# A change to a kernel

A Trainium2 kernel in Tile for eight cores. Each change is traced through the code before it is run; then its result is given, and at the end why.

## The inputs

From the reference program:

~~~python
D_MODEL = 1024
BATCH = 1
SEQ = 512
DEPTH = 2
LRU_WIDTH = D_MODEL // 2
LRU_BLOCKS = 8
LRU_BLOCK = LRU_WIDTH // LRU_BLOCKS
CONV_WIDTH = 4
LRU_C = 8.0
RET_HEADS = 8
RET_DIM = 64
RET_WIDTH = RET_HEADS * RET_DIM
RET_CHUNK = 128
RET_THETA = 10000.0
AB_IN = 2 * LRU_WIDTH + 4 * RET_WIDTH
AB_OUT = LRU_WIDTH + RET_WIDTH
NSA_HEADS = 16
NSA_KV_GROUPS = 4
NSA_HEAD_DIM = 64
NSA_REP = NSA_HEADS // NSA_KV_GROUPS
KV_WIDTH = NSA_KV_GROUPS * NSA_HEAD_DIM
CMP_LEN = 32
CMP_STRIDE = 16
SLC_LEN = 64
SLC_TOPK = 16
WINDOW = 512
NSA_QBLOCK = 32
ROPE_THETA = 500000.0
ROT_DIM = NSA_HEAD_DIM // 4
NSA_IN = NSA_HEADS * NSA_HEAD_DIM + 6 * KV_WIDTH + 3 * NSA_HEADS
FFN_HIDDEN = ((8 * D_MODEL // 3 + 255) // 256) * 256
EPS = 1e-6
NEG = -1e30
BIG = 1e30
N_EVEN = (DEPTH + 1) // 2
N_ODD = DEPTH // 2
kernel_name = 'hybrid_rglru_retention_nsa'
~~~

The reference program's inputs, by name, type and shape, before any split over the cores:

~~~text
x: bfloat16 [1, 512, 1024]
attn_norm: bfloat16 [2, 1024]
ab_w_in: bfloat16 [1, 1024, 3072]
conv_w: bfloat16 [1, 4, 512]
conv_b: bfloat16 [1, 512]
gate_a_w: bfloat16 [1, 8, 64, 64]
gate_a_b: bfloat16 [1, 512]
gate_x_w: bfloat16 [1, 8, 64, 64]
gate_x_b: bfloat16 [1, 512]
lru_lambda: bfloat16 [1, 512]
ab_w_out: bfloat16 [1, 1024, 1024]
nsa_w_in: bfloat16 [1, 1024, 2608]
cmp_pe_k: bfloat16 [1, 32, 64]
cmp_k_w1: bfloat16 [1, 2048, 64]
cmp_k_w2: bfloat16 [1, 64, 64]
cmp_pe_v: bfloat16 [1, 32, 64]
cmp_v_w1: bfloat16 [1, 2048, 64]
cmp_v_w2: bfloat16 [1, 64, 64]
nsa_w_out: bfloat16 [1, 1024, 1024]
ffn_norm: bfloat16 [2, 1024]
ffn_w1: bfloat16 [2, 1024, 2816]
ffn_w3: bfloat16 [2, 1024, 2816]
ffn_w2: bfloat16 [2, 2816, 1024]
final_norm: bfloat16 [1024]
~~~

## The kernel

This version passes the check below. Parts that the changes do not touch are left out, as marked.

~~~python
import math
import numpy as np
import ml_dtypes
import concourse.bass as bass
from concourse import mybir
BF = mybir.dt.bfloat16
F32 = mybir.dt.float32
AF = mybir.ActivationFunctionType
OP = mybir.AluOpType
AX = mybir.AxisListType
GROUP = [list(range(8))]
EPS = 1e-6
# ... lines 13 to 29 left out
def _tables():
# ... lines 31 to 67 left out
    q31 = np.ones((128, 1))
# ... lines 69 to 78 left out
    for h in range(8):
        lg = math.log1p(-(2.0 ** (-5.0 - h)))
# ... lines 81 to 83 left out
def kernel(tc, ins, outs):
# ... lines 85 to 90 left out
    def gate(dma, after):
        tc.add_manual_dep(dma.ins, after.ins.name,
                          mybir.DependencyInfo(mybir.DependencyClass.Sync, mybir.DependencyReason.DATA),
                          reason="pace weight loads")
    from contextlib import ExitStack
    with ExitStack() as st:
        W = st.enter_context(tc.sbuf_pool(name="weights", bufs=1))
        T = st.enter_context(tc.sbuf_pool(name="work", bufs=1))
# ... lines 99 to 105 stand in the diff
        nc.scalar.dma_start(out=gain_r[0:16], in_=ins["attn_norm"].rearrange("l (k p) -> (l k) p", p=128))
        big = W.tile([128, nbig], BF, name="big")
        nc.sync.dma_start(out=big[:, 0:128], in_=big_d[:, 0:128])
        nab = cols["rperm"][0] + 128
        def tab(n):
            o, w = cols[n]
            return big[:, o:o + w]
        ident = tab("ident")
        small = W.tile([128, 16], BF, name="small")
# ... lines 115 to 127 stand in the diff
        for i in range(4):
            load_wab(i)
        nc.scalar.dma_start(out=small[0:64, 0:4], in_=ins["conv_w"][0].rearrange("k c -> c k"), allow_slow_non_contiguous=True)
        nc.scalar.dma_start(out=small[0:64, 4:5], in_=ins["conv_b"].rearrange("o c -> c o"), allow_slow_non_contiguous=True)
        nc.sync.dma_start(out=gw[0:64, 64:128], in_=ins["gate_a_w"][0, 0])
        nc.sync.dma_start(out=gw[0:64, 0:64], in_=ins["gate_x_w"][0, 0])
        nc.sync.dma_start(out=small[64:128, 5:6], in_=ins["gate_a_b"].rearrange("o c -> c o"), allow_slow_non_contiguous=True)
        nc.sync.dma_start(out=small[0:64, 5:6], in_=ins["gate_x_b"].rearrange("o c -> c o"), allow_slow_non_contiguous=True)
        def load_late():
            r = [load_wab(5), load_wab(4)]
            r.append(nc.sync.dma_start(out=big[:, 128:nab], in_=big_d[:, 128:nab]))
            r.append(nc.sync.dma_start(out=dec[:], in_=dec_d[bass.ds(pid * 128, 128), :]))
            nc.sync.dma_start(out=gain_r[16:32], in_=ins["ffn_norm"].rearrange("l (k p) -> (l k) p", p=128))
            nc.sync.dma_start(out=gain_r[32:40], in_=ins["final_norm"].rearrange("(k p) -> k p", p=128))
            nc.sync.dma_start(out=pe_r[:, 0:64], in_=ins["cmp_pe_k"][0])
            nc.sync.dma_start(out=pe_r[:, 64:128], in_=ins["cmp_pe_v"][0])
            return r
        ones = W.tile([128, 128], BF, name="ones")
        nc.vector.memset(ones[:], 1.0)
        avg = W.tile([128, 128], BF, name="avg")
        nc.vector.memset(avg[:], 1.0 / 1024)
        ones_f = W.tile([128, 1], F32, name="ones_f")
        nc.vector.memset(ones_f[:], 1.0)
        eps = W.tile([128, 1], F32, name="eps")
        nc.vector.memset(eps[:], EPS)
        avgf = W.tile([128, 1], F32, name="avgf")
        nc.vector.memset(avgf[:], 1.0 / 128)
        avg64 = W.tile([128, 128], BF, name="avg64")
        nc.vector.memset(avg64[:], 1.0 / 64)
        wos, w1, w3 = {}, {}, {}
        w2 = W.tile([128, 8, 3, 1024], BF, name="w2")
        w2s = [w2, w2]
# ... lines 160 to 165 stand in the diff
        hid2 = W.tile([128, 8, 64], BF, name="hid2")
        nc.gpsimd.memset(hid2[:], 0.0)
        def load_wo():
            r = []
            wo = wos[0] = W.tile([128, 8, 1024], BF, tag="wo", name="wo")
            for q in range(4):
                for half in range(2):
                    r.append(nc.sync.dma_start(
                        out=wo[half * 64:half * 64 + 64, 2 * q:2 * q + 2],
                        in_=ins["ab_w_out"][0, half * 512 + q * 128:half * 512 + q * 128 + 128, :].rearrange("(r p) n -> p r n", p=64)))
            return r
        def load_w13(l):
            w1[l] = W.tile([128, 8, 352], BF, tag="w1", name="w1")
            w3[l] = W.tile([128, 8, 352], BF, tag="w3", name="w3")
            return [nc.sync.dma_start(out=w[l][:, 4 * h:4 * h + 4], in_=ins[n][l, 512 * h:512 * h + 512].rearrange("(k p) f -> p k f", p=128))
                    for h in range(2) for w, n in ((w1, "ffn_w1"), (w3, "ffn_w3"))]
        def load_w2(l, j, lo=0, hi=8):
            kk = 96 if j == 2 else 128
            return [nc.sync.dma_start(out=w2s[l][0:kk, c, j], in_=ins["ffn_w2"][l, c * 352 + j * 128:c * 352 + j * 128 + kk, :]) for c in range(lo, hi)]
# ... lines 185 to 187 left out
        def load_wn(js):
            r = []
            g64 = (pid // 2) * 64
            for i, j in ((128, 2), (192, 4), (256, 0), (320, 1), (384, 3), (448, 5)):
                if i in js:
                    r.append(nc.sync.dma_start(out=wn[:, :, i:i + 64], in_=re_n(src_n[:, bass.ds(g64 + (1024 + j * 256), 64)])))
            return r
        def load_wq():
            return [nc.sync.dma_start(out=wn[:, :, 0:128], in_=re_n(src_n[:, bass.ds(pid * 128, 128)])),
                    nc.sync.dma_start(out=wn[:, :, 512:518], in_=re_n(src_n[:, bass.ds(pid * 6 + 2560, 6)]), allow_slow_non_contiguous=True)]
        def load_ntab():
            return [nc.sync.dma_start(out=big[:, nab:], in_=big_d[:, nab:])]
        def load_cmp():
            r = []
            for h in range(2):
                r.append(nc.sync.dma_start(out=c1[0:64, 16 * h:16 * h + 16, 0:64], in_=ins["cmp_k_w1"][0, 1024 * h:1024 * h + 1024].rearrange("(l d) e -> d l e", d=64)))
                r.append(nc.sync.dma_start(out=c1[64:128, 16 * h:16 * h + 16, 64:128], in_=ins["cmp_v_w1"][0, 1024 * h:1024 * h + 1024].rearrange("(l d) e -> d l e", d=64)))
            r.append(nc.sync.dma_start(out=c2k[0:64, 0:64], in_=ins["cmp_k_w2"][0]))
            r.append(nc.sync.dma_start(out=c2v[64:128, :], in_=ins["cmp_v_w2"][0]))
            return r
        def load_wno():
            wno = wos[1] = W.tile([128, 8, 1024], BF, tag="wo", name="wno")
            return [nc.sync.dma_start(out=wno[:, 2 * i:2 * i + 2], in_=ins["nsa_w_out"][0, 256 * i:256 * i + 256].rearrange("(r p) n -> p r n", p=128)) for i in range(4)]
        def paced(mm, load):
            for d in load():
                gate(d, mm)
        def prime(func):
            d = T2.tile([1, 1], F32, tag="prime", name="prime")
            nc.scalar.activation(d[:], ones_f[0:1], func)
# ... lines 217 to 228 stand in the diff
            with tc.collective(replica_groups=GROUP, shared_outs=[hall[0][:], hall[1][:], rall[:]], sems=3) as cc:
                ps = P.tile([128, 64], F32, tag="nrm", bufs=1, name="nrm")
                incs = []
                sqs = []
                for hf in range(2):
                    a, b = 4 * hf, 4 * hf + 4
                    O = produce(hf)
                    if gi == 0:
                        nc.vector.tensor_copy(hT[:, a:b], O[:])
# ... lines 238 to 257 stand in the diff
        def hk(hall, k):
            return hall[k // 4][:, k % 4]
        def tok_scale(P, rall, tag):
            ps = P.tile([128, 4], F32, tag=tag, bufs=1, name="ptok")
            for b in range(4):
                nc.tensor.matmul(ps[:, b:b + 1], rall[:, b * 128:b * 128 + 128], avgf[:], start=True, stop=True)
            rt = T.tile([128, 4], F32, tag="rt", bufs=2, name="rt")
            nc.vector.tensor_copy(rt[:], ps[:])
            return rt
        def alltoall(dst, src):
            with tc.collective(replica_groups=GROUP, shared_outs=[dst[:]], sems=1) as cc:
                (recv,) = cc.sems
                inc = cc.remote_dma_broadcast_einops(dst[:], src[:], remote_sem=recv, rearrange="R p S f -> S p R f")
                cc.wait_inc(recv, inc, acquire=[dst[:]])
        def ffn(P, l, hall, rall, pace={}):
# ... lines 273 to 275 left out
            with tc.collective(replica_groups=GROUP, shared_outs=[t[:] for t in hrs], sems=3) as cc:
                AB = {}
                def mms(j, m, ks):
                    if j not in AB:
                        AB[j] = (P.tile([128, 512], F32, tag="A", bufs=2, name="A"), P.tile([128, 512], F32, tag="B", bufs=2, name="B"))
# ... lines 281 to 288 stand in the diff
                for j, m in chunks:
                    mms(j, m, range(4, 8) if j < 2 else range(8))
                    A, B = AB[j]
                    s1 = T2.tile([128, 512], F32, tag="s1", name="s1")
                    nc.vector.tensor_tensor(s1[0:m], A[0:m, :], rall[0:m], OP.mult)
                    s2 = T2.tile([128, 512], F32, tag="silu", name="silu")
# ... lines 295 to 301 stand in the diff
                    cc.wait_inc(cc.sems[j], incs[j], acquire=[hrs[j][:]])
            O = [P.tile([128, 4, 64], F32, tag=f"O{i}", bufs=1, name=f"O{i}") for i in range(2)]
            def mm2(j, kk, ms):
                for m in ms:
# ... lines 306 to 313 stand in the diff
                    mm2(1, 128, range(8))
                mm2(2, 96, range(4 * hf, 4 * hf + 4))
                return O[hf]
            return produce
        def out_proj(P, recv, w, load=None):
            O = [P.tile([128, 4, 64], F32, tag=f"O{i}", bufs=1, name=f"O{i}") for i in range(2)]
            def produce(hf):
                for m in range(4 * hf, 4 * hf + 4):
                    for c in range(8):
                        mm = nc.tensor.matmul(O[hf][:, m % 4], w[:, c, m * 128:m * 128 + 128], recv[:, c, :], start=(c == 0), stop=(c == 7))
                        if m == 0 and c == 0 and load:
                            paced(mm, load)
                return O[hf]
            return produce
        prime(AF.Sqrt)
        with tc.psum_pool(name="p0", bufs=1) as P:
            gp = P.tile([128, 40], BF, name="gp")
            nc.tensor.transpose(gp[:, 0:16], gain_r[0:16], ident[0:16, 0:16])
            nc.vector.tensor_copy(gT[:, 0:16], gp[:, 0:16])
            def produce(hf):
                xT = P.tile([128, 4, 64], BF, name=f"xT{hf}")
# ... lines 335 to 349 stand in the diff
        prime(AF.Exp)
        nc.vector.tensor_scalar(sp, nlam, 0.0, None, OP.max)
        nc.vector.tensor_tensor(sp, sp, l1, OP.add)
# ... lines 353 to 368 stand in the diff
            xyp = B.tile([128, 516], BF, name="xyp")
            nc.gpsimd.memset(xyp[:, 0:3], 0.0)
            xc = B.tile([128, 512], BF, name="xc")
            nc.gpsimd.memset(xc[:], 0.0)
            cr = B.tile([128, 512], F32, name="cr")
            nc.vector.tensor_tensor(cr[:], tab("rcos"), rall, OP.mult)
            sr = B.tile([128, 512], F32, name="sr")
            nc.gpsimd.tensor_tensor(sr[:], tab("rsin"), rall, OP.mult)
            pA = P.tile([128, 512], F32, name="pA")
            pB = P.tile([128, 512], F32, name="pB")
            pC = P.tile([128, 512], F32, name="pC")
            pV = P.tile([128, 4, 64], F32, name="pV")
# ... lines 381 to 388 stand in the diff
            pD = P.tile([128, 512], F32, tag="s2", name="pD")
            for k in range(4):
                nc.tensor.matmul(pD[:], dg[:, k], xyp[:, k:k + 512], start=(k == 0), stop=(k == 3))
            nc.scalar.activation(xc[0:64], pD[0:64, :], AF.Identity, bias=sf[0:64, 4:5])
# ... lines 393 to 396 left out
            rt = tok_scale(P, rall, "s0")
            for b in range(4):
                for k in range(8):
                    nc.tensor.matmul(pV[:, b], hk(hall, k)[:, 2 * b:2 * b + 2, :].rearrange("p a t -> p (a t)"), wv[:, k], start=(k == 0), stop=(k == 7))
            vb = B.tile([128, 4, 64], BF, name="vb")
            nc.vector.tensor_tensor(vb[:], pV[:], rt[:].unsqueeze(2).to_broadcast([128, 4, 64]), OP.mult)
            pG = P.tile([128, 512], F32, tag="s2", name="pG")
            nc.tensor.matmul(pG[:], gw[:], xc[:], start=True, stop=True)
            th = B.tile([128, 512], F32, name="th")
            nc.scalar.activation(th[:], pG[:], AF.Tanh, bias=hb, scale=0.5)
# ... lines 407 to 444 left out
            nc.vector.tensor_reduce(gv[:], osq[:], AX.X, OP.add)
            nc.scalar.activation(gv[:], gv[:], AF.Sqrt, bias=eps[:], scale=1.0 / 64)
            prime(AF.Gelu_apprx_tanh)
            gel = B.tile([64, 512], BF, name="gel")
            nc.scalar.activation(gel[:], xyp[64:128, 3:515], AF.Gelu_apprx_tanh)
            prime(AF.Sqrt)
            nc.vector.reciprocal(gv[:], gv[:])
            on = B.tile([128, 4, 64], BF, name="on")
            nc.vector.tensor_tensor(on[:], pO[:], gv[:].unsqueeze(2).to_broadcast([128, 4, 64]), OP.mult)
            pT = P.tile([64, 512], BF, tag="s2", name="pT")
            for b in range(4):
                nc.tensor.transpose(pT[:, b * 128:b * 128 + 128], on[:, b], ident)
            nc.vector.scalar_tensor_tensor(n1[:], aa[:], 1.0, n1[:], OP.add, OP.mult)
            nc.vector.tensor_tensor(ix[:], ix[:], n1[:], OP.mult)
            hh = B.tile([64, 512], F32, name="hh")
            nc.vector.tensor_tensor_scan(hh[:], aa[:], ix[:], 0.0, OP.mult, OP.add)
            ab = B.tile([128, 8, 64], BF, name="ab")
            sg = thg
# ... lines 463 to 659 stand in the diff
            pF = P.tile([128, 4, 128], BF, tag="A", bufs=2, name="pF")
            for hf in range(2):
                a, b = 4 * hf, 4 * hf + 4
                O = prod(hf)
                nc.vector.tensor_tensor(hT[:, a:b], hT[:, a:b], O[:], OP.add)
                sq = T.tile([128, 4, 64], BF, tag=f"sq{hf}", name=f"sq{hf}")
                nc.scalar.activation(sq[:], hT[:, a:b], AF.Square)
                hg = T.tile([128, 4, 64], BF, tag=f"hb{hf}", name=f"hb{hf}")
                nc.vector.tensor_tensor(hg[:], hT[:, a:b], gT[:, 32 + a:32 + b].unsqueeze(2).to_broadcast([128, 4, 64]), OP.mult)
                for k in range(4):
                    nc.tensor.transpose(pF[hf * 64:hf * 64 + 64, k], hg[:, k], ident)
                for t in range(2):
                    for k in range(4):
                        nc.tensor.matmul(ps[t * 64:t * 64 + 64], sq[:, k], avg[:, 0:1], start=(hf == 0 and k == 0), stop=(hf == 1 and k == 3), skip_group_check=True)
            rstd = T.tile([128, 1], F32, name="rstdf")
            nc.scalar.activation(rstd[:], ps[:], AF.Sqrt, bias=eps[:])
            nc.vector.reciprocal(rstd[:], rstd[:])
# ... lines 677 to 679 left out
            with tc.collective(replica_groups=GROUP, shared_outs=[oall[:]], sems=1) as cc:
                (recv,) = cc.sems
                inc = cc.remote_dma_broadcast_einops(oall[:], of[:], remote_sem=recv, repeat="R p f -> S p R f")
                cc.wait_inc(recv, inc, acquire=[oall[:]])
            for hf in range(2):
                eng = nc.sync if hf == 0 else nc.scalar
                eng.dma_start(out=out[0, :, hf * 512:hf * 512 + 512].rearrange("(r t) c -> t r c", t=64),
                              in_=oall[hf * 64:hf * 64 + 64])
~~~

## The check

Each version is built for the chip and then run in the instruction-level simulator with its race detector on. The run must end, and the outputs must be finite and agree with the reference within bounds. A version can fail by a data race, a semaphore race, a deadlock, NaN or inf, wrong values, a read of memory that it has not written, or a refusal by the build. The simulator fills memory that was never written with NaN and refuses most reads of bytes that still belong to an earlier tile. Tile gives a tile its slot at its first write; tiles of one tag take their slots in the order in which the code first writes them, while other ready work may be reordered; a deadlock over slots is found when the kernel is built. The race detector takes semaphore waits and drains, with what follows from them, as order. Queue order serves between TensorE's matmuls and transposes, except in the row-tile case below; on another engine it does not order a compute instruction's write after an earlier compute instruction's read, whatever the distance. It also counts as data races, when nothing orders them, two engines on one PSUM bank and 32-partition quadrant, reads included; two matmuls from different row tiles of one tiling mode into one bank and quadrant; and two Pool instructions in which different Q7 cores both read or both write the same 16 partitions, the cores being counted from each operand's start partition. A wait on an engine's compute instruction covers its earlier compute instructions. Most reads of SBUF or PSUM bytes last written under another tensor's name are refused, padding included.

## Change 1, to the kernel above

~~~diff
--- before.py
+++ after.py
@@ -99,7 +99,6 @@
         T2 = st.enter_context(tc.sbuf_pool(name="work2", bufs=2))
         st.enter_context(tc.manual_schedule(engines={mybir.EngineType.Activation, mybir.EngineType.SP}))
         pid = nc.sync.partition_id()
-        pid2 = nc.scalar.partition_id()
         xm = T.tile([64, 1024], BF, name="xm")
         nc.sync.dma_start(out=xm[:], in_=ins["x"][0])
         gain_r = W.tile([40, 128], BF, name="gain_r")
@@ -115,13 +114,15 @@
         nc.vector.memset(small[:], 0.0)
         gw = W.tile([128, 128], BF, name="gw")
         nc.vector.memset(gw[:], 0.0)
+        zero = W.tile([128, 512], BF, name="zero")
+        nc.vector.memset(zero[:], 0.0)
         nc.scalar.dma_start(out=small[64:128, 6:7], in_=ins["lru_lambda"].rearrange("o c -> c o"), allow_slow_non_contiguous=True)
         wab = W.tile([128, 8, 384], BF, name="wab")
         dec = W.tile([128, 512], BF, name="dec")
         pe_r = W.tile([32, 128], BF, name="pe_r")
         order = [1, 0, 2, 3, 5, 4]
         def load_wab(i):
-            eng, p_ = ((nc.sync, pid), (nc.scalar, pid2))[i % 2]
+            eng, p_ = nc.sync, pid
             return eng.dma_start(
                 out=wab[:, :, i * 64:(i + 1) * 64],
                 in_=ins["ab_w_in"][0, :, bass.ds(p_ * 64 + order[i] * 512, 64)].rearrange("(k p) c -> p k c", p=128))
@@ -160,6 +161,7 @@
         wn = W.tile([128, 8, 518], BF, name="wn")
         c1 = W.tile([128, 32, 128], BF, name="c1")
         c2k = W.tile([128, 128], BF, name="c2k")
+        nc.vector.memset(c1[:], 0.0)
         nc.vector.memset(c2k[:], 0.0)
         c2v = W.tile([128, 64], BF, name="c2v")
         nc.vector.memset(c2v[:], 0.0)
@@ -217,12 +219,32 @@
         def load_wno():
             wno = wos[1] = W.tile([128, 8, 1024], BF, tag="wo", name="wno")
             return [nc.sync.dma_start(out=wno[:, 4 * i:4 * i + 4], in_=ins["nsa_w_out"][0, 512 * i:512 * i + 512].rearrange("(r p) n -> p r n", p=128)) for i in range(2)]
+        qq = W.tile([128, 2, 512], BF, name="qq")
+        kk = W.tile([128, 2, 512], BF, name="kk")
+        kvc = W.tile([128, 512], BF, name="kvc")
+        va = W.tile([128, 4, 2, 65], BF, name="va")
+        kcp = W.tile([128, 128], BF, name="kcp")
+        ge = W.tile([128, 128], BF, name="ge")
+        vca = W.tile([128, 65], BF, name="vca")
+        gt = W.tile([128, 4, 6], F32, name="gt")
+        for t in (qq, kk):
+            nc.gpsimd.memset(t[64:128], 0.0)
+        nc.gpsimd.memset(kcp[:], 0.0)
+        nc.gpsimd.memset(ge[:], 0.0)
+        nc.gpsimd.memset(vca[:], 0.0)
+        nc.gpsimd.memset(vca[0:31, 64:65], 1.0)
+        nc.gpsimd.memset(va[:], 1.0)
         hT = T.tile([128, 8, 64], F32, name="hT")
         gT = W.tile([128, 40], F32, name="gT")
         def bcast_t(ap):
             return ap.unsqueeze(2).to_broadcast([128, 8, 64])
         def bcast_k(ap):
             return ap.unsqueeze(1).to_broadcast([128, 8, 64])
+        last = {}
+        def warm(P, n):
+            ps = P.tile([128, 512], F32, tag="warm", bufs=1, name="warm")
+            for i in range(n):
+                nc.tensor.matmul(ps[:], ident, zero[:], start=True, stop=True)
         def gather(P, gi, produce, late=None):
             hall = [T.tile([128, 4, 8, 64], BF, tag=f"hall{i}", bufs=2, name=f"hall{i}") for i in range(2)]
             rall = T.tile([128, 8, 64], F32, tag="rall", bufs=2, name="rall")
@@ -238,20 +260,22 @@
                     else:
                         nc.vector.tensor_tensor(hT[:, a:b], hT[:, a:b], O[:], OP.add)
                     hb = T.tile([128, 4, 64], BF, tag=f"hb{hf}", name=f"hb{hf}")
-                    mul = nc.vector.tensor_tensor(hb[:], hT[:, a:b], gT[:, gi * 8 + a:gi * 8 + b].unsqueeze(2).to_broadcast([128, 4, 64]), OP.mult)
+                    nc.vector.tensor_tensor(hb[:], hT[:, a:b], gT[:, gi * 8 + a:gi * 8 + b].unsqueeze(2).to_broadcast([128, 4, 64]), OP.mult)
                     incs.append(cc.remote_dma_broadcast_einops(hall[hf][:], hb[:], remote_sem=cc.sems[hf], repeat="R p k f -> S p k R f"))
                     sq = T.tile([128, 4, 64], BF, tag=f"sq{hf}", name=f"sq{hf}")
                     nc.scalar.activation(sq[:], hT[:, a:b], AF.Square)
                     sqs.append(sq)
-                if late:
-                    paced(mul, late)
                 for k in range(8):
                     nc.tensor.matmul(ps[:], avg[:], sqs[k // 4][:, k % 4], start=(k == 0), stop=(k == 7))
                 std = T.tile([128, 64], F32, tag="std", name="std")
                 nc.scalar.activation(std[:], ps[:], AF.Sqrt, bias=eps[:])
                 rstd = T.tile([128, 64], F32, tag="rstd", name="rstd")
-                nc.vector.reciprocal(rstd[:], std[:])
+                rec = nc.vector.reciprocal(rstd[:], std[:])
+                if late:
+                    paced(rec, late)
+                last["rec"] = rec
                 incs.append(cc.remote_dma_broadcast_einops(rall[:], rstd[:], remote_sem=cc.sems[2], repeat="R p f -> S p R f"))
+                warm(P, 5)
                 for i, t in enumerate((hall[0], hall[1], rall)):
                     cc.wait_inc(cc.sems[i], incs[i], acquire=[t[:]])
             return hall, rall[:].rearrange("p a b -> p (a b)")
@@ -281,8 +305,6 @@
                     for ps, w in zip(AB[j], (w1[l], w3[l])):
                         for k in ks:
                             mm = nc.tensor.matmul(ps[0:m, :], w[:, k, j * 128:j * 128 + m], hk(hall, k), start=(k == 0), stop=(k == 7))
-                            if k == 4 and ps is AB[j][0] and ("up", j) in pace:
-                                paced(mm, pace["up", j])
                 mms(0, 128, range(4))
                 mms(1, 128, range(4))
                 incs = []
@@ -295,7 +317,9 @@
                     nc.scalar.activation(s2[0:m], s1[0:m], AF.Silu)
                     nc.vector.tensor_tensor(s2[0:m], s2[0:m], rall[0:m], OP.mult)
                     hid = hid2 if j == 2 else T.tile([128, 8, 64], BF, tag=f"hid{j}", name=f"hid{j}")
-                    nc.vector.tensor_tensor(hid[0:m].rearrange("p s t -> p (s t)"), s2[0:m], B[0:m, :], OP.mult)
+                    op = nc.vector.tensor_tensor(hid[0:m].rearrange("p s t -> p (s t)"), s2[0:m], B[0:m, :], OP.mult)
+                    if ("hid", j) in pace:
+                        paced(op, pace["hid", j])
                     incs.append(cc.remote_dma_broadcast_einops(hrs[j][:], hid[:], remote_sem=cc.sems[j], rearrange="R p S f -> S p R f"))
                 prime(AF.Sqrt)
                 for j in range(3):
@@ -306,8 +330,6 @@
                     for c in range(8):
                         mm = nc.tensor.matmul(O[m // 4][:, m % 4], w2s[l][0:kk, c, j, m * 128:m * 128 + 128], hrs[j][0:kk, c],
                                               start=(j == 0 and c == 0 and m % 4 == 0), stop=(j == 2 and c == 7), skip_group_check=True)
-                        if m == 0 and c == 0 and ("down", j) in pace:
-                            paced(mm, pace["down", j])
             def produce(hf):
                 if hf == 0:
                     mm2(0, 128, range(8))
@@ -335,15 +357,12 @@
                 for k in range(4):
                     nc.tensor.transpose(xT[:, k], xm[:, (4 * hf + k) * 128:(4 * hf + k) * 128 + 128], ident[0:64, 0:64])
                 return xT
-            hall, rall = gather(P, 0, produce, load_late)
-            gp2 = P.tile([128, 40], BF, name="gp2")
-            nc.tensor.transpose(gp2[:], gain_r[:], ident[0:40, 0:40])
-            nc.vector.tensor_copy(gT[:, 16:40], gp2[:, 16:40])
+            hall, rall = gather(P, 0, produce, lambda: load_late() + load_wo() + load_w13(0) + load_w2(0, 0))
         sm = W.tile([128, 12], F32, name="sm")
         lam = slice(64, 128)
         nlam, alam, e1, l1, sp, cneg, cpos = (sm[lam, i:i + 1] for i in range(7))
         hb = sm[:, 7:8]
-        nc.vector.tensor_scalar(nlam, small[lam, 6:7], -1.0, None, OP.mult)
+        first = nc.vector.tensor_scalar(nlam, small[lam, 6:7], -1.0, None, OP.mult)
         nc.vector.tensor_tensor(alam, nlam, small[lam, 6:7], OP.min)
         nc.scalar.activation(e1, alam, AF.Exp)
         nc.scalar.activation(l1, e1, AF.Ln, bias=1.0)
@@ -353,16 +372,17 @@
         nc.vector.tensor_scalar(cneg, sp, -4.0, None, OP.mult)
         nc.vector.tensor_scalar(cpos, sp, 2.0, None, OP.mult)
         sf = W.tile([128, 16], F32, name="sf")
-        nc.vector.tensor_copy(sf[:], small[:])
+        second = nc.vector.tensor_copy(sf[:], small[:])
         dg = W.tile([128, 4, 128], BF, name="dg")
         for k in range(4):
             nc.vector.tensor_scalar(dg[:, k], ident, sf[:, k:k + 1], None, OP.mult)
         wvm = W.tile([128, 8], F32, name="wvm")
-        nc.vector.tensor_reduce(wvm[:], wab[:, :, 320:384], AX.X, OP.add)
+        third = nc.vector.tensor_reduce(wvm[:], wab[:, :, 320:384], AX.X, OP.add)
         nc.vector.tensor_scalar(wvm[:], wvm[:], 1.0 / 64, None, OP.mult)
+        for i in (first, second, third):
+            gate(i, last["rec"])
         wv = W.tile([128, 8, 64], BF, name="wv")
         nc.vector.tensor_tensor(wv[:], wab[:, :, 320:384], wvm[:].unsqueeze(2).to_broadcast([128, 8, 64]), OP.subtract)
-        nc.gpsimd.memset(c1[:], 0.0)
         nc.vector.tensor_scalar(hb, sf[:, 5:6], 0.5, None, OP.mult)
         abr = T.tile([128, 8, 64], BF, tag="rcv", name="rcv")
         with tc.psum_pool(name="pab", bufs=1) as P, tc.sbuf_pool(name="ab", bufs=1) as B:
@@ -381,8 +401,6 @@
             def proj(i, ps):
                 for k in range(8):
                     mm = nc.tensor.matmul(ps[:], wab[:, k, i * 128:i * 128 + 128], hk(hall, k), start=(k == 0), stop=(k == 7))
-                    if i == 0 and k == 4:
-                        paced(mm, lambda: load_wo() + load_w13(0) + load_w2(0, 0))
             proj(0, pA)
             nc.vector.tensor_tensor(xyp[:, 3:515], pA[:], rall, OP.mult)
             proj(1, pB)
@@ -463,197 +481,169 @@
             nc.gpsimd.tensor_scalar(sg[:], thg[:], 0.5, 0.5, OP.mult, OP.add)
             nc.gpsimd.tensor_tensor(sg[:], sg[:], gs[:], OP.mult)
             nc.vector.tensor_tensor(ab[64:128].rearrange("p a b -> p (a b)"), pT[:], sg[:], OP.mult)
-            nc.vector.tensor_tensor(ab[0:64].rearrange("p a b -> p (a b)"), hh[:], gel[:], OP.mult)
+            fin = nc.vector.tensor_tensor(ab[0:64].rearrange("p a b -> p (a b)"), hh[:], gel[:], OP.mult)
+            paced(fin, lambda: load_w2(0, 1, 0, 4))
             alltoall(abr, ab)
+            gp2 = P.tile([128, 40], BF, tag="s0", name="gp2")
+            nc.tensor.transpose(gp2[:], gain_r[:], ident[0:40, 0:40])
+            nc.vector.tensor_copy(gT[:, 16:40], gp2[:, 16:40])
         with tc.psum_pool(name="po0", bufs=1) as P:
-            hall, rall = gather(P, 2, out_proj(P, abr, wos[0], lambda: load_w2(0, 1, 0, 4)))
+            hall, rall = gather(P, 2, out_proj(P, abr, wos[0]), lambda: load_w2(0, 1, 4, 8) + load_w2(0, 2))
         with tc.psum_pool(name="ffn0", bufs=1) as P:
-            prod = ffn(P, 0, hall, rall, {
-                ("up", 0): lambda: load_w2(0, 1, 4, 8) + load_w2(0, 2, 0, 2),
-                ("up", 2): lambda: load_w2(0, 2, 2, 5),
-                ("down", 0): lambda: load_w2(0, 2, 5, 8) + load_wq(),
-                ("down", 1): lambda: load_wn((128, 192)) + load_ntab(),
-            })
-            hall, rall = gather(P, 1, prod)
+            prod = ffn(P, 0, hall, rall, {("hid", 1): lambda: load_wq() + load_wn((128, 192)) + load_ntab() + load_wn((256, 320)) + load_cmp()})
+            hall, rall = gather(P, 1, prod, lambda: load_wn((384, 448)) + load_wno() + load_w13(1) + load_w2(1, 0) + load_w2(1, 1, 0, 4))
             prime(AF.Exp)
         orc = T.tile([128, 8, 64], BF, tag="rcv", name="rcv")
         with tc.sbuf_pool(name="nsa", bufs=1) as B:
-            qq = B.tile([128, 2, 512], BF, name="qq")
-            kk = B.tile([128, 2, 512], BF, name="kk")
-            kvc = B.tile([128, 512], BF, name="kvc")
-            va = B.tile([128, 4, 2, 65], BF, name="va")
-            kcp = B.tile([128, 128], BF, name="kcp")
-            ge = B.tile([128, 128], BF, name="ge")
-            vca = B.tile([128, 65], BF, name="vca")
-            gt = B.tile([128, 4, 6], F32, name="gt")
-            for t in (qq, kk):
-                nc.gpsimd.memset(t[64:128], 0.0)
-            nc.gpsimd.memset(kcp[:], 0.0)
-            nc.gpsimd.memset(ge[:], 0.0)
-            nc.gpsimd.memset(vca[:], 0.0)
-            nc.gpsimd.memset(vca[0:31, 64:65], 1.0)
-            nc.gpsimd.memset(va[:], 1.0)
-            with tc.psum_pool(name="pn1", bufs=1) as P:
+            with tc.psum_pool(name="pn", bufs=1) as P:
+                def bank(n):
+                    return P.tile([128, 512], F32, tag="m", bufs=4, name=n)
                 cr = B.tile([128, 512], F32, name="ncr")
                 nc.vector.tensor_tensor(cr[:], tab("ncos"), rall, OP.mult)
                 sr = B.tile([128, 512], F32, name="nsr")
                 nc.gpsimd.tensor_tensor(sr[:], tab("nsin"), rall, OP.mult)
-                pKV = P.tile([128, 512], F32, name="pKV")
-                pQ = P.tile([128, 512], F32, name="pQ")
-                pK = P.tile([128, 512], F32, name="pK")
+                pKV, pQ, pK, pCb = (bank(n) for n in ("pKV", "pQ", "pK", "pCb"))
                 for ks in (range(4), range(4, 8)):
-                    for ps, c in ((pQ, 0), (pK, 128)):
+                    for ps, c in ((pKV, 256), (pQ, 0), (pK, 128)):
                         for k in ks:
-                            mm = nc.tensor.matmul(ps[:], wn[:, k, c:c + 128], hk(hall, k), start=(k == 0), stop=(k == 7))
-                            if c == 0 and k == 4:
-                                paced(mm, lambda: load_wn((384, 448)) + load_wn((256, 320)) + load_cmp() + load_wno() + load_w13(1) + load_w2(1, 0) + load_w2(1, 1) + load_w2(1, 2))
-                for src, dst, sc in ((pQ, qq, 0.125), (pK, kk, 1.0)):
+                            nc.tensor.matmul(ps[:], wn[:, k, c:c + 128], hk(hall, k), start=(k == 0), stop=(k == 7))
+                pT = P.tile([128, 32], BF, tag="ST", bufs=2, name="pT")
+                nc.tensor.transpose(pT[:], pe_r[:], ident[0:32, 0:32])
+                peT = B.tile([128, 32], BF, name="peT")
+                nc.vector.tensor_copy(peT[:], pT[:])
+                nc.vector.tensor_tensor(kvc[:], pKV[:], rall, OP.mult)
+                pBias = P.tile([128, 1], F32, tag="ST", bufs=2, name="pBias")
+                for l in range(32):
+                    nc.tensor.matmul(pBias[:], c1[:, l], peT[:, l:l + 1], start=(l == 0), stop=(l == 31))
+                def rot(src, dst, sc):
                     a1 = B.tile([128, 512], BF, tag="a1", bufs=2, name="a1")
                     a2 = B.tile([128, 512], BF, tag="a2", bufs=2, name="a2")
                     nc.vector.tensor_tensor(a1[:], src[:], cr[:], OP.mult)
                     nc.vector.tensor_tensor(a2[:], src[:], sr[:], OP.mult)
                     for h in range(2):
-                        pp = P.tile([128, 512], F32, tag="rp", bufs=2, name="rp")
+                        pp = P.tile([128, 512], F32, tag="ST", bufs=2, name="rp")
                         nc.tensor.matmul(pp[0:64, :], ident[:, h * 64:h * 64 + 64], a1[:], start=True, stop=False)
                         nc.tensor.matmul(pp[0:64, :], tab("nperm")[:, h * 64:h * 64 + 64], a2[:], start=False, stop=True)
                         nc.scalar.activation(dst[0:64, h], pp[0:64, :], AF.Copy, scale=sc)
-                rt = tok_scale(P, rall, "x1")
+                rot(pQ, qq, 0.125)
+                pCm = pCb[:, 0:31]
+                for l in range(32):
+                    nc.tensor.matmul(pCm, c1[:, l], kvc[:, l:l + 481:16], start=(l == 0), stop=(l == 31))
+                rot(pK, kk, 1.0)
+                cb = B.tile([128, 1], F32, name="cb")
+                nc.vector.tensor_copy(cb[:], pBias[:])
+                y, z = (B.tile([128, 31], F32, name=n_) for n_ in ("cy", "cz"))
+                nc.vector.tensor_scalar(y[:], pCm, cb[:], None, OP.add)
+                nc.vector.tensor_tensor(z[:], y[:], y[:], OP.mult)
+                nc.vector.tensor_scalar(z[:], z[:], 0.044715, 1.0, OP.mult, OP.add)
+                nc.vector.tensor_tensor(z[:], z[:], y[:], OP.mult)
+                nc.scalar.activation(z[:], z[:], AF.Tanh, scale=math.sqrt(2.0 / math.pi))
+                nc.vector.tensor_scalar(y[:], y[:], 0.5, None, OP.mult)
+                nc.vector.scalar_tensor_tensor(ge[:, 0:31], z[:], 1.0, y[:], OP.add, OP.mult)
+                rt = tok_scale(P, rall, "S")
                 rth = B.tile([128, 4], F32, name="rth")
                 nc.vector.tensor_scalar(rth[:], rt[:], 0.5, None, OP.mult)
                 for b in range(4):
-                    pv = P.tile([128, 134], F32, tag="pv", bufs=2, name="pv")
+                    pv = P.tile([128, 134], F32, tag="S", bufs=2, name="pv")
                     for k in range(8):
                         nc.tensor.matmul(pv[:], hk(hall, k)[:, 2 * b:2 * b + 2, :].rearrange("p a t -> p (a t)"), wn[:, k, 384:518], start=(k == 0), stop=(k == 7))
-                    nc.vector.tensor_scalar(va[:, b, :, 0:64], pv[:, 0:128].rearrange("p (a c) -> p a c", a=2), rt[:, b:b + 1], None, OP.mult)
+                    nc.scalar.activation(va[:, b, :, 0:64], pv[:, 0:128].rearrange("p (a c) -> p a c", a=2), AF.Copy, scale=rt[:, b:b + 1])
                     nc.scalar.activation(gt[:, b], pv[:, 128:134], AF.Tanh, scale=rth[:, b:b + 1])
-                nc.vector.tensor_scalar(gt[:], gt[:], 0.5, 0.5, OP.mult, OP.add)
-                nc.vector.tensor_tensor(gt[:, 0, 0:6:3], gt[:, 0, 0:6:3], tab("q31"), OP.mult)
-                for k in range(8):
-                    nc.tensor.matmul(pKV[:], wn[:, k, 256:384], hk(hall, k), start=(k == 0), stop=(k == 7))
-                nc.vector.tensor_tensor(kvc[:], pKV[:], rall, OP.mult)
-            with tc.psum_pool(name="pn2", bufs=1) as P:
-                acc = P.tile([128, 4, 512], F32, name="acc")
+                nc.gpsimd.tensor_scalar(gt[:], gt[:], 0.5, 0.5, OP.mult, OP.add)
+                nc.gpsimd.tensor_tensor(gt[:, 0, 0:6:3], gt[:, 0, 0:6:3], tab("q31"), OP.mult)
+                pKc = pCb[:, 64:95]
+                nc.tensor.matmul(pKc, c2k[:], ge[:, 0:31], start=True, stop=True)
+                k1 = B.tile([128, 31], BF, name="k1")
+                k2 = B.tile([128, 31], BF, name="k2")
+                nc.vector.tensor_tensor(k1[:], pKc, tab("ncos")[:, 31:512:16], OP.mult)
+                nc.vector.tensor_tensor(k2[:], pKc, tab("nsin")[:, 31:512:16], OP.mult)
+                pVc = pCb[:, 128:192]
+                nc.tensor.matmul(pVc, ge[:], c2v[:], start=True, stop=True)
+                nc.vector.tensor_copy(vca[:, 0:64], pVc)
+                pKp = pCb[:, 192:223]
+                nc.tensor.matmul(pKp, ident, k1[:], start=True, stop=False)
+                nc.tensor.matmul(pKp, tab("nperm"), k2[:], start=False, stop=True)
+                nc.vector.tensor_copy(kcp[:, 0:31], pKp)
+                acc = [None] * 4
                 def acc_at(I, i):
-                    return acc[:, I, i * 65:i * 65 + 65]
-                units = [(h, br) for h in range(2) for br in range(2)]
-                dgs, ptss = {}, {}
-                def scores(u):
-                    h, br = units[u]
-                    dgm = dgs[u] = B.tile([128, 4, 128], BF, tag="dgm", bufs=3, name="dgm")
-                    for I in range(4):
+                    if acc[I] is None:
+                        acc[I] = bank(f"acc{I}")
+                    return acc[I][:, i * 65:i * 65 + 65]
+                dgs, pts = {}, {}
+                def steps(u):
+                    if u == "c":
+                        sc, pr, vl = [], [], []
+                        def s_all():
+                            pSc = P.tile([128, 8, 31], F32, tag="S", bufs=2, name="pSc")
+                            for h in range(2):
+                                for I in range(4):
+                                    i = h * 4 + I
+                                    nc.tensor.matmul(pSc[:, i], qq[:, h, I * 128:I * 128 + 128], kcp[:, 0:31], start=True, stop=False)
+                                    nc.tensor.matmul(pSc[:, i], ident, tab("maskc")[:, I * 31:I * 31 + 31], start=False, stop=True)
+                            nmc = B.tile([128, 8], F32, name="nmc")
+                            nc.vector.tensor_reduce(nmc[:], pSc[:], AX.X, OP.max, negate=True)
+                            for h in range(2):
+                                dgs[u, h] = B.tile([128, 4, 128], BF, tag="dgc", bufs=2, name="dgc")
+                                for I in range(4):
+                                    nc.gpsimd.tensor_scalar(dgs[u, h][:, I], ident, nmc[:, h * 4 + I:h * 4 + I + 1], None, OP.mult)
+                        def p_h(h):
+                            pST = P.tile([128, 512], F32, tag="ST", bufs=2, name="pST")
+                            nc.tensor.matmul(pST[:], kcp[:], qq[:, h, :], start=True, stop=False)
+                            nc.tensor.matmul(pST[:], ident, tab("maskcT"), start=False, stop=False)
+                            nc.tensor.matmul(pST[:], ones[:], dgs[u, h][:], start=False, stop=True)
+                            pts[u, h] = B.tile([128, 512], BF, tag="ptc", bufs=2, name="ptc")
+                            nc.scalar.activation(pts[u, h][:], pST[:], AF.Exp)
+                        def v_h(h):
+                            for I in range(4):
+                                nc.tensor.matmul(acc_at(I, h * 3), pts[u, h][:, I * 128:I * 128 + 128], vca[:], start=True, stop=True)
+                        nop = lambda: None
+                        return [s_all, nop, nop, nop], [nop, lambda: p_h(0), nop, lambda: p_h(1)], [nop, lambda: v_h(0), nop, lambda: v_h(1)]
+                    h, br = u // 2, u % 2
+                    def s_i(I):
+                        if I == 0:
+                            dgs[u] = B.tile([128, 4, 128], BF, tag="dgm", bufs=3, name="dgm")
                         n = (I + 1) * 128
                         pS = P.tile([128, 512], F32, tag="S", bufs=2, name="pSx")
                         nc.tensor.matmul(pS[:, 0:n], qq[:, h, I * 128:I * 128 + 128], kk[:, br, 0:n], start=True, stop=False)
                         nc.tensor.matmul(pS[:, n - 128:n], ident, tab("mask"), start=False, stop=True)
                         nm = B.tile([128, 1], F32, tag="nm", bufs=8, name="nm")
                         nc.vector.tensor_reduce(nm[:], pS[:, 0:n], AX.X, OP.max, negate=True)
-                        nc.vector.tensor_scalar(dgm[:, I], ident, nm[:], None, OP.mult)
-                def probs(u):
-                    h, br = units[u]
-                    pts = ptss[u] = []
-                    for J in (3, 2, 1, 0):
+                        (nc.gpsimd if I < 2 else nc.vector).tensor_scalar(dgs[u][:, I], ident, nm[:], None, OP.mult)
+                    def p_j(J):
                         n = 512 - 128 * J
                         pST = P.tile([128, 512], F32, tag="ST", bufs=2, name="pST")
                         nc.tensor.matmul(pST[:, 0:n], kk[:, br, J * 128:J * 128 + 128], qq[:, h, J * 128:512], start=True, stop=False)
                         nc.tensor.matmul(pST[:, 0:128], ident, tab("maskT"), start=False, stop=False)
                         nc.tensor.matmul(pST[:, 0:n], ones[:], dgs[u][:, J:4].rearrange("p a b -> p (a b)"), start=False, stop=True)
-                        pt = B.tile([128, n], BF, tag=f"pt{J}", bufs=2, name=f"pt{J}")
-                        nc.scalar.activation(pt[:, 0:n], pST[:, 0:n], AF.Exp)
-                        pts.insert(0, pt)
-                def values(u):
-                    h, br = units[u]
-                    for I in range(4):
+                        pts[u, J] = B.tile([128, n], BF, tag=f"pt{J}", bufs=2, name=f"pt{J}")
+                        nc.scalar.activation(pts[u, J][:, 0:n], pST[:, 0:n], AF.Exp)
+                    def v_i(I):
                         for J in range(I + 1):
-                            nc.tensor.matmul(acc_at(I, h * 3 + 1 + br), ptss[u][J][:, (I - J) * 128:(I - J) * 128 + 128], va[:, J, br], start=(J == 0), stop=(J == I))
-                def compress():
-                    pT = P.tile([128, 32], BF, tag="S", bufs=2, name="pT")
-                    nc.tensor.transpose(pT[:], pe_r[:], ident[0:32, 0:32])
-                    peT = B.tile([128, 32], BF, name="peT")
-                    nc.vector.tensor_copy(peT[:], pT[:])
-                    pB_ = P.tile([128, 1], F32, tag="ST", bufs=2, name="pBias")
-                    for l in range(32):
-                        nc.tensor.matmul(pB_[:], c1[:, l], peT[:, l:l + 1], start=(l == 0), stop=(l == 31))
-                    cb = B.tile([128, 1], F32, name="cb")
-                    nc.vector.tensor_copy(cb[:], pB_[:])
-                    pCm = P.tile([128, 31], F32, tag="S", bufs=2, name="pCm")
-                    for l in range(32):
-                        nc.tensor.matmul(pCm[:], c1[:, l], kvc[:, l:l + 481:16], start=(l == 0), stop=(l == 31))
-                    y, z = (B.tile([128, 31], F32, name=n_) for n_ in ("cy", "cz"))
-                    nc.vector.tensor_scalar(y[:], pCm[:], cb[:], None, OP.add)
-                    nc.vector.tensor_tensor(z[:], y[:], y[:], OP.mult)
-                    nc.vector.tensor_scalar(z[:], z[:], 0.044715, 1.0, OP.mult, OP.add)
-                    nc.vector.tensor_tensor(z[:], z[:], y[:], OP.mult)
-                    nc.scalar.activation(z[:], z[:], AF.Tanh, scale=math.sqrt(2.0 / math.pi))
-                    nc.vector.tensor_scalar(y[:], y[:], 0.5, None, OP.mult)
-                    nc.vector.scalar_tensor_tensor(ge[:, 0:31], z[:], 1.0, y[:], OP.add, OP.mult)
-                    pKc = P.tile([128, 31], F32, tag="S", bufs=2, name="pKc")
-                    nc.tensor.matmul(pKc[:], c2k[:], ge[:, 0:31], start=True, stop=True)
-                    k1 = B.tile([128, 31], BF, name="k1")
-                    k2 = B.tile([128, 31], BF, name="k2")
-                    nc.vector.tensor_tensor(k1[:], pKc[:], tab("ncos")[:, 31:512:16], OP.mult)
-                    nc.vector.tensor_tensor(k2[:], pKc[:], tab("nsin")[:, 31:512:16], OP.mult)
-                    pKp = P.tile([128, 31], F32, tag="S", bufs=2, name="pKp")
-                    nc.tensor.matmul(pKp[:], ident, k1[:], start=True, stop=False)
-                    nc.tensor.matmul(pKp[:], tab("nperm"), k2[:], start=False, stop=True)
-                    nc.vector.tensor_copy(kcp[:, 0:31], pKp[:])
-                    pVc = P.tile([128, 64], F32, tag="S", bufs=2, name="pVc")
-                    nc.tensor.matmul(pVc[:], ge[:], c2v[:], start=True, stop=True)
-                    nc.vector.tensor_copy(vca[:, 0:64], pVc[:])
-                def cmp_scores():
-                    pSc = P.tile([128, 8, 31], F32, tag="S", bufs=2, name="pSc")
-                    for h in range(2):
-                        for I in range(4):
-                            i = h * 4 + I
-                            nc.tensor.matmul(pSc[:, i], qq[:, h, I * 128:I * 128 + 128], kcp[:, 0:31], start=True, stop=False)
-                            nc.tensor.matmul(pSc[:, i], ident, tab("maskc")[:, I * 31:I * 31 + 31], start=False, stop=True)
-                    nmc = B.tile([128, 8], F32, name="nmc")
-                    nc.vector.tensor_reduce(nmc[:], pSc[:], AX.X, OP.max, negate=True)
-                    for h in range(2):
-                        dgm = dgs["c", h] = B.tile([128, 4, 128], BF, tag="dgc", bufs=2, name="dgc")
-                        for I in range(4):
-                            nc.gpsimd.tensor_scalar(dgm[:, I], ident, nmc[:, h * 4 + I:h * 4 + I + 1], None, OP.mult)
-                def cmp_probs():
-                    for h in range(2):
-                        pST = P.tile([128, 512], F32, tag="ST", bufs=2, name="pST")
-                        nc.tensor.matmul(pST[:], kcp[:], qq[:, h, :], start=True, stop=False)
-                        nc.tensor.matmul(pST[:], ident, tab("maskcT"), start=False, stop=False)
-                        nc.tensor.matmul(pST[:], ones[:], dgs["c", h][:], start=False, stop=True)
-                        pt = B.tile([128, 512], BF, tag="ptc", bufs=2, name="ptc")
-                        nc.scalar.activation(pt[:], pST[:], AF.Exp)
-                        for I in range(4):
-                            nc.tensor.matmul(acc_at(I, h * 3), pt[:, I * 128:I * 128 + 128], vca[:], start=True, stop=True)
-                scores(0)
-                scores(1)
-                probs(0)
-                compress()
-                scores(2)
-                values(0)
-                probs(1)
-                cmp_scores()
-                scores(3)
-                values(1)
-                probs(2)
-                cmp_probs()
-                values(2)
-                probs(3)
+                            nc.tensor.matmul(acc_at(I, h * 3 + 1 + br), pts[u, J][:, (I - J) * 128:(I - J) * 128 + 128], va[:, J, br], start=(J == 0), stop=(J == I))
+                    return ([lambda I=I: s_i(I) for I in range(4)], [lambda J=J: p_j(J) for J in range(4)], [lambda I=I: v_i(I) for I in range(4)])
+                all_steps = [steps(u) for u in (0, 1, "c", 2, 3)]
+                for r in range(len(all_steps) + 2):
+                    for i in range(4):
+                        for lag in range(3):
+                            if 0 <= r - lag < len(all_steps):
+                                all_steps[r - lag][lag][i]()
                 prime(AF.Sqrt)
-                values(3)
                 oT = B.tile([128, 8, 64], BF, name="oT")
-                rl = B.tile([128, 4, 6], F32, name="rl")
-                nc.vector.reciprocal(rl[:], acc[:, :, 64:64 + 65 * 6:65])
-                nc.vector.tensor_tensor(rl[:], rl[:], gt[:], OP.mult)
                 for I in range(4):
+                    rl = B.tile([128, 6], F32, tag="rl", bufs=2, name="rl")
+                    nc.vector.reciprocal(rl[:], acc[I][:, 64:64 + 65 * 6:65])
+                    nc.vector.tensor_tensor(rl[:], rl[:], gt[:, I], OP.mult)
                     ot = B.tile([128, 3, 2, 64], BF, tag="ot", bufs=2, name="ot")
                     nc.vector.tensor_tensor(ot[:].rearrange("p b h d -> p h b d"),
-                                            acc[:, I, 0:390].rearrange("p (h b d) -> p h b d", h=2, b=3)[:, :, :, 0:64],
-                                            rl[:, I].rearrange("p (h b) -> p h b", h=2).unsqueeze(3).to_broadcast([128, 2, 3, 64]), OP.mult)
+                                            acc[I][:, 0:390].rearrange("p (h b d) -> p h b d", h=2, b=3)[:, :, :, 0:64],
+                                            rl[:].rearrange("p (h b) -> p h b", h=2).unsqueeze(3).to_broadcast([128, 2, 3, 64]), OP.mult)
                     pOT = P.tile([128, 128], F32, tag="ST", bufs=2, name="pOT")
                     for b in range(3):
                         nc.tensor.matmul(pOT[:], ot[:, b].rearrange("p h d -> p (h d)"), ident, start=(b == 0), stop=(b == 2))
                     nc.scalar.activation(oT[:, 2 * I:2 * I + 2].rearrange("p a b -> p (a b)"), pOT[:], AF.Copy)
                 alltoall(orc, oT)
         with tc.psum_pool(name="po1", bufs=1) as P:
-            hall, rall = gather(P, 3, out_proj(P, orc, wos[1]))
+            hall, rall = gather(P, 3, out_proj(P, orc, wos[1]), lambda: load_w2(1, 1, 4, 8) + load_w2(1, 2))
         with tc.psum_pool(name="ffn1", bufs=1) as P:
             prod = ffn(P, 1, hall, rall)
             ps = P.tile([128, 1], F32, tag="nrm", bufs=1, name="nrm")
~~~

### Trace

1. The diff, hunk by hunk.
 - `pid2` goes. `zero` [128,512] BF (1 KiB) arrives, and all `load_wab` DMAs go on SP.
 - `c1` is cleared by VectorE early, no longer by Pool.
 - `qq`, `kk`, `kvc`, `va`, `kcp`, `ge`, `vca`, `gt` move from pool "nsa" to "weights" with their memsets. `warm` gets PSUM tag "warm"; `last` is a dict.
 - `gather`: `late` is gated on `rec`; `warm(P, 5)` is added.
 - `ffn`: the "up" and "down" gates go, and ("hid", j) arrives.
 - p0: `gp2` moves to "pab", tag "s0". More loads are in `late`. Three VectorE instructions are gated on `rec`.
 - ab: the load gated in `proj` goes, and `paced(fin, ...)` arrives.
 - NSA: one PSUM pool "pn" with tags "m" (4), "ST" (2), "S" (2); `pCb` holds four small results; the attention loop is pipelined. `gt` arithmetic moves to Pool, `va` writes to ScalarE.
 - `gather` 3 gets a `late`.

2. PSUM banks, 8 per partition.
 - p0: gp, xT0, xT1, nrm, warm = 5.
 - po0 and po1: O0, O1, nrm, warm = 4.
 - ffn0: A 2, B 2, O0, O1, nrm, warm = 8, exactly full.
 - ffn1 has no `gather`: 7, and `pF` uses tag "A".
 - pn: 4 + 2 + 2 = 8.
 - `gp2` shares the existing tag "s0", so "pab" gains no bank.
 Every printed total fits.

3. SBUF: "weights" gains qq 2048, kk 2048, kvc 1024, va 1040, zero 1024 and about 750 more bytes per partition, near 7.8 KiB. "nsa" gives most of that back. `nbig` is left out, so the total cannot be formed. The visible large ones (w2 49152, wo 16384, w1 and w3 11264, wn 8288, c1 8192, wab 6144, halls 16384) are far below the roughly 208 KiB usable.

4. Does any moved load come after its reader, or overwrite live data?
 - `wab` pieces 5 and 4 come in `late` of gather 0, before `third` reads `wab[:, :, 320:384]`.
 - w2 is one tile for both layers. Layer 0: j=0 in gather 0; j=1 c 0..3 at `fin`, c 4..7 in gather 2; j=2 in gather 2. All 24 pieces precede `ffn` 0.
 - Layer 1: j=0 and j=1 c 0..3 in `late` of gather 1. `late` is called after `produce(0)` and `produce(1)`, so all layer-0 `mm2` reads are already traced and Tile adds the write-after-read waits. The rest comes in gather 3, before `ffn` 1.
 - `load_wno` and `load_w13(1)` reuse slots of tags "wo", "w1", "w3" whose readers precede them.
 - wn: 0:128, 512:518, 128, 192, 256, 320 at ("hid", 1), and 384, 448 in gather 1. All 518 columns are written before NSA.
 - `load_wno` appears with 4 pieces in the listing and 2 in the diff's context; both cover all 8 rows.

5. Can SP's fixed order deadlock? Its DMAs wait on `rec`, `fin` or the j=1 `op`, each depending only on earlier phases. `rec` needs local `ps`, not the receipt of that gather. Layer-1 w2 loads wait on matmuls that precede `rec`. No wait points forwards.

6. `gate(i, last["rec"])` makes `first`, `second`, `third` wait on `rec`, which is fed by `std`, `ps`, `sqs`. None of them reads `sm`, `sf` or `wvm`, so there is no cycle.

7. `warm`: five full-bank matmuls of `ident` by `zero`. `zero` is memset before, and `ident` was loaded with `big[:, 0:128]`. All start and stop. Nobody reads the bank, and it is its own bank beside "nrm". Closed.

8. `gp2` transposes all 40 rows of `gain_r`: 0:16 loaded at the top, 16:40 in `load_late`. `gT[:, 16:40]` is first read in gather 2, after "pab". Gather 0 uses 0:8, gather 1 uses 8:16. Closed.

9. Memsets: `qq[64:128]` and `kk[64:128]` are zero, and `rot` writes only 0:64. `ge`, `kcp` keep zero columns from 31 on; `va`, `vca` keep their ones column. `c1` gets its zeros before `load_cmp`. The names now keep permanent space, so no other tile's bytes return. `load_w2` has a local `kk` and `mm2` a parameter `kk`; neither rebinds the outer one. Whether lines 407 to 444 rebind one of the moved names is left out.

10. `pCb` is one bank with pCm 0:31, pKc 64:95, pVc 128:192, pKp 192:223. Could pVc's start land between pKp's two matmuls and clear its bits? The Trainium skill's PSUM page says a start clears the bits, not the data, of the whole bank on the written quadrants. pVc is read by the `vca` copy on VectorE, and Tile serializes two engines on one bank of one tensor, so pKp's first matmul follows that copy and thus pVc. Likewise pVc follows the `k1`, `k2` reads, and pKc needs `ge`, which comes from pCm. Each group is finished before the next start. Closed.

11. Tag "ST": pT, pBias, then four rp. pBias is read by `cb`, traced after `rot(pK)`. With two slots, does an rp block for ever? `nc.vector.tensor_copy(cb[:], pBias[:])` needs only pBias, and VectorE is outside `manual_schedule`, so it can release the slot early. The other slot also cycles through the ScalarE copies, which follow trace order. No cycle.

12. Tag "m": pKV, pQ, pK, pCb, then acc0..acc3 at round 2. pKV ends at `kvc`, pQ and pK at `rot`, pCb at the `kcp` copy. None of these waits on acc.

13. The pipeline list is 0, 1, "c", 2, 3 over rounds 0..6.
 - Round 0: s of unit 0. Round 1: s of 1, p of 0.
 - Round 2: `s_all`, p of 1, v of 0. `v_i(3)` reads pts[0, 0..3], made in round 1.
 - Round 4: s of 3, p of 2, v of "c". pt{J} with two slots: unit 2 takes unit 0's, last read in round 2.
 - Round 6: v of 3.
 dgm with three slots and ptc, dgc with two suffice. Each acc bank receives columns 0, 65, ..., 325, whose groups run one after another. PE accesses to one bank keep queue order, so a later start meets only finished groups. All 390 columns are written before `rl` and `ot`.

14. Operands. Pool `tensor_scalar` and `tensor_tensor` on `gt`, `q31`, `ident`, `nm` are all in SBUF, with no PSUM. The mix of BF and F32 on Pool resembles `sr`. The `va` write is an ACTIVATE with a [128,1] SBUF scale; the ScalarE page allows pointer scales and PSUM input. `k1`, `k2`, `y` take one PSUM input each.

15. `tok_scale(P, rall, "S")` asks for `bufs=1`, while other "S" tiles ask for 2. How the builder settles that is not shown. With one slot or two, ptok, pv, pSx and pSc are each written, read and released in order, so no slot deadlock follows.

16. Weighing: no printed line gives a fault. The riskiest new access is the shared bank `pCb`, closed by the `vca` copy that separates pVc from pKp. What remains is the mixed `bufs` on tag "S" and lines left out. The forecast is a pass.

Verdict before the run: it passes the check (chance of passing: 69 in 100).

### Result

The version was refused by the build.

~~~text
   AssertionError: In a pool, same tags must have the same bufs, align_bytes and offset, but bufs 2 != 1 or align_bytes 32 != 32 or offset None != None for S
~~~

## Trying a fix

The message says that tiles of tag "S" in one pool must agree on `bufs`, and here 2 stands against 1. The 1 comes from `tok_scale`, whose `ptok` tile has a fixed `bufs=1`; change 1 now calls it as `tok_scale(P, rall, "S")` in pool "pn". The 2 comes from `pv`, the next "S" tile traced; `pSc` and `pSx` also ask for 2. Step 15 named this mix but judged it by slot order only. Before the change, the tag "x1" kept `ptok` apart. The repair must give `ptok` two slots in "pn" and leave one for "s0" in "pab", where `gp2` takes the pool's 1. A tag of its own would need a ninth bank, and lowering all "S" tiles to 1 would drop the double buffering.

~~~diff
--- before.py
+++ after.py
@@ -282,6 +282,6 @@
         def hk(hall, k):
             return hall[k // 4][:, k % 4]
-        def tok_scale(P, rall, tag):
-            ps = P.tile([128, 4], F32, tag=tag, bufs=1, name="ptok")
+        def tok_scale(P, rall, tag, bufs=1):
+            ps = P.tile([128, 4], F32, tag=tag, bufs=bufs, name="ptok")
             for b in range(4):
                 nc.tensor.matmul(ps[:, b:b + 1], rall[:, b * 128:b * 128 + 128], avgf[:], start=True, stop=True)
@@ -541,5 +541,5 @@
                 nc.vector.tensor_scalar(y[:], y[:], 0.5, None, OP.mult)
                 nc.vector.scalar_tensor_tensor(ge[:, 0:31], z[:], 1.0, y[:], OP.add, OP.mult)
-                rt = tok_scale(P, rall, "S")
+                rt = tok_scale(P, rall, "S", 2)
                 rth = B.tile([128, 4], F32, name="rth")
                 nc.vector.tensor_scalar(rth[:], rt[:], 0.5, None, OP.mult)
~~~

All "S" tiles in "pn" now ask for 2, and "s0" stays at 1. The bank total remains 4 + 2 + 2 = 8. `ptok` is released by the `rt` copy, so it blocks neither `pv` nor the scores. The printed tags "m", "ST", "A" and "warm" each agree. What the first refusal may hide is the rest of the build and the run in the simulator: the ScalarE `Copy` with a pointer scale, the space totals, and the reuse of `pCb`. None shows a fault on the printed lines. Chance of passing: 66 in 100.

The patched version passed the check.

The run confirms that all "S" tiles in "pn" can ask for 2 and that the rest of change 1, as patched, passes the build and the simulator; the patched version was not run on a chip. The patch cures the fault for the check. It gives up no overlap and no part of the change. The default `bufs=1` keeps the other printed call, with tag "s0", as it was, and no other printed place needs mending.

## Why change 1 failed

One tag in one pool is one set of slots, so every request for it must come to the same count; the build's assertion states that rule, and asks the same of `align_bytes` and `offset`. Before the change two things protected these lines: `ptok` had a tag of its own, and it stood in "pn1" while the "S" tiles stood in "pn2". Merging both pools into "pn" would have been harmless for `ptok` had the call kept a separate tag, bank total aside.

On a chip. The build refuses this version, so no program exists and nothing reaches a chip.

The trace in hindsight. Step 15 went wrong. It saw the two counts, then wrote "How the builder settles that is not shown" and tested only for a slot deadlock, assuming that one or the other count would be taken. The right question was whether the two requests can stand together. The printed code pointed to the answer: before the change each repeated tag carries one count at its printed uses within a pool, with `bufs=2` rewritten on each "ST" and "S" tile. Step 2 also counted "S" as two slots without testing that figure against `ptok`.

Step 13 says that unit 2's pt tiles reuse unit 0's slots, "last read in round 2". Unit 2's `p_j` runs in round 4, so that holds. Step 16 said that no printed line gives a fault, although both `bufs` values are printed. It ranked `pCb` as the riskiest access, and the patched version passed with `pCb` unchanged; the mixed count, which it listed beside the lines left out as what remained open, was the fault.

To carry over. When pools are merged or a helper is given another tag, list every tile request for that tag in that pool, the helper's own `bufs=` included, and require the counts to be equal, taking the pool's `bufs` for a request that names none; `align_bytes` and `offset` must agree too.
